# A change to a kernel

A Trainium2 kernel in Tile. Each change is traced through the code before it is run; then its result is given, and at the end why.

## The inputs

From the reference program:

~~~python
D_MODEL = 2048
BATCH = 1
SEQ = 256
DEPTH = 2
N_MIXERS = 2
N_HGRN_LAYERS = (DEPTH + N_MIXERS - 1) // N_MIXERS
N_NSA_LAYERS = DEPTH // N_MIXERS
RMS_EPS = 1e-6
HGRN_HEAD_DIM = 128
HGRN_HEADS = D_MODEL // HGRN_HEAD_DIM
HGRN_WIDTH = HGRN_HEADS * HGRN_HEAD_DIM
HGRN_CHUNK = 64
NSA_HEAD_DIM = 128
NSA_HEADS = D_MODEL // NSA_HEAD_DIM
NSA_KV_GROUPS = 4
NSA_HPG = NSA_HEADS // NSA_KV_GROUPS
NSA_WIDTH = NSA_HEADS * NSA_HEAD_DIM
NSA_KV_WIDTH = NSA_KV_GROUPS * NSA_HEAD_DIM
N_BRANCH = 3
CMP_BLOCK = 32
CMP_STRIDE = 16
SEL_BLOCK = 64
N_SELECT = 16
WINDOW = 512
PHI_HIDDEN = 128
Q_BLOCK = 32
NSA_PROJ_SIZES = (NSA_WIDTH,) + (NSA_KV_WIDTH,) * 6 + (NSA_HEADS * N_BRANCH, NSA_WIDTH)
NSA_PROJ = sum(NSA_PROJ_SIZES)
NUM_BUCKETS = 32
MAX_DISTANCE = 128
NEG_INF = -1e30
FORCE_SCORE = 1e9
kernel_name = "hybrid_hgrn2_nsa_interleaved"
_first_inputs = setup_inputs
_narrow_inputs = setup_inputs
~~~

The reference program's inputs, by name, type and shape:

~~~text
x: float32 [1, 256, 2048]
norm_gains: float32 [2, 2048]
final_gain: float32 [2048]
rel_bias: float32 [32, 16]
hgrn_lb: float32 [3, 2048]
hgrn_w_in: float32 [1, 2048, 8192]
hgrn_head_gain: float32 [1, 128]
hgrn_w_out: float32 [1, 2048, 2048]
nsa_w_in: float32 [1, 2048, 7216]
nsa_pe_k: float32 [1, 32, 128]
nsa_pe_v: float32 [1, 32, 128]
nsa_phi_k_w1: float32 [1, 4096, 128]
nsa_phi_k_b1: float32 [1, 128]
nsa_phi_k_w2: float32 [1, 128, 128]
nsa_phi_v_w1: float32 [1, 4096, 128]
nsa_phi_v_b1: float32 [1, 128]
nsa_phi_v_w2: float32 [1, 128, 128]
nsa_w_out: float32 [1, 2048, 2048]
~~~

## The kernel

This version passes the check below. Parts that the changes do not touch are left out, as marked.

~~~python
from contextlib import ExitStack
import concourse.bass as bass
import concourse.tile as tile
from concourse import mybir
from concourse._compat import with_exitstack
from concourse.masks import make_identity
F32 = mybir.dt.float32
F32R = mybir.dt.float32r
I32 = mybir.dt.int32
U32 = mybir.dt.uint32
AF = mybir.ActivationFunctionType
ALU = mybir.AluOpType
AX = mybir.AxisListType
P = 128
D = 2048
S = 256
KT = D // P
NH = 16
HD = 128
G = 4
EPS = 1e-6
NEG = -1e30
PIECE = 1024
RAW_BUFS = 6
SPLIT_BUFS = 5
LOAD_AHEAD = 8
SPLIT_AHEAD = 5
CMP_BLOCK = 32
CMP_STRIDE = 16
NCMP = (S - CMP_BLOCK) // CMP_STRIDE + 1
QSCALE = HD ** -0.5
BUCKETS = 32
T5_LO = [0, 1, 2, 3, 4, 5, 6, 7, 8, 9, 10, 11, 12, 13, 14, 15]
T5_LO += [min(n for n in range(16, 129) if n ** 16 >= 16 ** 16 * 8 ** k) for k in range(16)]
C_Q, C_KC, C_VC, C_KS, C_VS, C_KW, C_VW, C_GATE, C_Z = 0, 2048, 2560, 3072, 3584, 4096, 4608, 5120, 5168
@with_exitstack
def kernel_body(ctx: ExitStack, tc: tile.TileContext, x, norm_gains, final_gain, rel_bias,
# ... lines 38 to 41 left out
    out_rows = out[0]
    w_in1, w_out1, w_in2, w_out2 = hgrn_w_in[0], hgrn_w_out[0], nsa_w_in[0], nsa_w_out[0]
    const = ctx.enter_context(tc.tile_pool(name="const", bufs=1))
    dram = ctx.enter_context(tc.tile_pool(name="dram", bufs=1, space=bass.MemoryType.DRAM))
    raws = ctx.enter_context(tc.tile_pool(name="raws", bufs=RAW_BUFS))
    splits = ctx.enter_context(tc.tile_pool(name="splits", bufs=SPLIT_BUFS))
    psm = ctx.enter_context(tc.tile_pool(name="psm", bufs=4, space=bass.MemoryType.PSUM))
    psa = ctx.enter_context(tc.tile_pool(name="psa", bufs=4, space=bass.MemoryType.PSUM))
    ypool = ctx.enter_context(tc.tile_pool(name="ypool", bufs=1))
    ctx.enter_context(tc.manual_schedule())
    def main_bank():
        return psm.tile([P, 512], F32, tag="main", name="mainps")
    def aux_bank():
        return psa.tile([P, 512], F32, tag="aux", name="auxps")
    gn = const.tile([32, P], F32, name="gn")
    nc.scalar.dma_start(gn, norm_gains.rearrange("a (h d) -> (a h) d", d=P))
    ident = const.tile([P, P], F32, name="ident")
    make_identity(nc, ident)
    nc.scalar.activation(ident[:, 0:1], ident[:, 0:1], AF.Identity)
    mhalf = const.tile([P, 8], F32, name="mhalf")
    nc.gpsimd.memset(mhalf, -0.5)
    def rstd_of(dst, ssq, n):
        nc.gpsimd.tensor_scalar(dst, ssq, 1.0 / n, EPS, op0=ALU.mult, op1=ALU.add)
        nc.gpsimd.tensor_tensor(dst, dst, mhalf[:, :dst.shape[-1]], op=ALU.pow)
    def bcast_rows(dst, scaled, rstd):
        yield
        tp = aux_bank()
        for tt in range(2):
            nc.tensor.transpose(tp[:, tt * P:(tt + 1) * P], rstd[:, tt:tt + 1].to_broadcast([P, P]), ident)
        yield
        nc.vector.tensor_copy(dst, tp[:, :S])
        nc.vector.tensor_scalar(scaled, tp[:, :S], QSCALE, None, op0=ALU.mult)
    plan = []
    loaded, parts = {}, {}
    steps = []
    state = {"load": 0, "hi": 0, "lo": 0}
    def per_piece(ncols):
        return max(1, PIECE // ncols)
    def add_own(load, fn, done=None):
        plan.append((dict(load=load, fn=fn, done=done, before=None), None, bool(done)))
    def add_chunk(w, c0, ncols, kind, src, done=None, before=None, late=False, extra=None, cuts=None):
        n = max(1, PIECE // ncols)
        if cuts is None:
            cuts = [list(range(k, min(k + n, KT))) for k in range(0, KT, n)]
        ch = dict(w=w, c0=c0, n=ncols, kind=kind, src=src, done=done, before=before, late=late)
        for i, kts in enumerate(cuts):
            plan.append((ch, kts, i == len(cuts) - 1))
            for more in (extra or {}).get(i, ()):
                more()
    def emit_load(i):
        ch, kts, _ = plan[i]
        raw = raws.tile([P, PIECE], F32, tag="raw", name="raw")
        if ch is None or "load" in ch:
            (kts if ch is None else ch["load"])(raw)
            return raw
        n = ch["n"]
        nc.sync.dma_start(raw[:, :len(kts) * n].rearrange("p (k c) -> p k c", c=n),
                          ch["w"][kts[0] * P:(kts[-1] + 1) * P, ch["c0"]:ch["c0"] + n]
                          .rearrange("(k p) c -> p k c", p=P))
        return raw
    def emit_hi(i):
        ch, kts, _ = plan[i]
        raw = loaded.pop(i)
        if ch is None:
            return None
        m = PIECE if kts is None else len(kts) * ch["n"]
        hi = splits.tile([P, PIECE], F32R, tag="hi", name="hi")
        nc.scalar.copy(hi[:, :m], raw[:, :m])
        return raw, hi
    def emit_lo(i):
        ch, kts, _ = plan[i]
        if ch is None:
            return
        m = PIECE if kts is None else len(kts) * ch["n"]
        raw, hi = parts[i]
        lo = splits.tile([P, PIECE], F32R, tag="lo", name="lo")
        nc.vector.tensor_sub(lo[:, :m], raw[:, :m], hi[:, :m].bitcast(F32))
        if kts is None:
            parts[i] = hi, lo
            return
        parts[i] = [t[:, :m].rearrange("p (k c) -> p k c", c=ch["n"]) for t in (hi, lo)]
    def mm3(dst, ah, al, bh, bl, first, last):
        for n, (a, b) in enumerate(((ah, bh), (ah, bl), (al, bh))):
            nc.tensor.matmul(dst, a, b, start=first and n == 0, stop=last and n == 2, skip_group_check=True)
    def emit_products(i, between=None):
# ... lines 127 to 142 left out
        def feature_major(k, hv, lv):
            for f in range(n // P):
                fs = slice(f * P, (f + 1) * P)
                mm3(ch["ps"][f // 2][:, (f % 2) * S:(f % 2 + 1) * S], hv[:, fs], lv[:, fs],
                    ah[:, k, :], al[:, k, :], k == 0 and f % 2 == 0, k == KT - 1)
        def token_major(k, hv, lv, tts):
            for tt in tts:
                ts = slice(tt * P, (tt + 1) * P)
                mm3(ch["ps"][tt], ah[:, k, ts], al[:, k, ts], hv, lv, k == 0 and (tt == 0 or not ch["one"]),
                    k == KT - 1)
# ... lines 153 to 161 left out
        for j, k in enumerate(kts):
# ... lines 163 to 166 left out
            if j == 0 and between:
                between()
    def run(gen, delay=0):
        def late():
            for _ in range(2 * delay):
                yield
            yield from gen
        steps.append(late())
    def advance():
        for g in list(steps):
            try:
                next(g)
            except StopIteration:
                steps.remove(g)
    def drain():
        while steps:
            advance()
    def beyond(i, ahead):
        while ahead > 0 and i < len(plan):
            ahead -= plan[i][0] is not None
            i += 1
        return i
    def prefetch(i, ahead):
        n = len(plan)
        while state["hi"] < beyond(i, ahead):
            parts[state["hi"]] = emit_hi(state["hi"])
            state["hi"] += 1
        while state["lo"] < beyond(i, ahead - 1):
            emit_lo(state["lo"])
            state["lo"] += 1
        while state["load"] < min(n, i + LOAD_AHEAD, state["lo"] + RAW_BUFS):
            loaded[state["load"]] = emit_load(state["load"])
            state["load"] += 1
    def start_piece(i):
        while state["hi"] <= min(i, len(plan) - 1):
            j = state["hi"]
            ch, kts, _ = plan[j]
            if ch and ch["before"]:
                ch["before"](kts)
            prefetch(j, 1)
            while state["lo"] <= j:
                emit_lo(state["lo"])
                state["lo"] += 1
            prefetch(j, 0)
# ... lines 211 to 228 left out
    x1_dram = dram.tile([S, D], F32, name="x1_dram")
    brev_dram = dram.tile([P, NH, 384], F32, name="brev_dram")
    ctxs = {n: ExitStack() for n in ("xg", "start")}
    xgp = ctxs["xg"].enter_context(tc.tile_pool(name="xgp", bufs=1))
    xh = xgp.tile([P, KT, S], F32R, name="xh")
    xl = xgp.tile([P, KT, S], F32R, name="xl")
    yh = ypool.tile([P, KT, S], F32R, name="yh")
    yl = ypool.tile([P, KT, S], F32R, name="yl")
    rstd0 = const.tile([P, 2], F32, name="rstd0")
    rstd1 = const.tile([P, 2], F32, name="rstd1")
    rbc = const.tile([P, S], F32, name="rbc")
    rbcq = const.tile([P, S], F32, name="rbcq")
    pcol = const.tile([P, 2, P], F32, name="pcol")
    gcol = const.tile([P, 32], F32, name="gcol")
    lb = const.tile([P, NH], F32, name="lb")
    oml = const.tile([P, NH], F32, name="oml")
    masks = const.tile([P, 6, 32], U32, name="masks")
    rowmask = const.tile([P, 1], F32, name="rowmask")
    rb2 = rbc[:, None, :].to_broadcast([P, 2, S])
    rbq2 = rbcq[:, None, :].to_broadcast([P, 2, S])
    pair = lambda ap: ap.rearrange("p (a t) -> p a t", a=2)
    hgain = pcol[:, 0, 48:49]
    sp = ctxs["start"].enter_context(tc.tile_pool(name="start", bufs=1))
    xt = sp.tile([P, 2, D], F32, name="xt")
    ssqp = sp.tile([P, 2, 4], F32, name="ssqp")
    ssq = sp.tile([P, 2], F32, name="ssq")
    junk = sp.tile([P, 512], F32, name="junk")
    def load_x(c):
        cs = slice(c * 256, (c + 1) * 256)
        nc.sync.dma_start(xt[:, :, cs], x_rows[:, cs].rearrange("(t p) c -> p t c", p=P))
# ... lines 259 to 274 left out
    def norm_x():
        for _ in range(3):
            yield
        for c in range(4):
            for tt in range(2):
                nc.scalar.activation(junk, xt[:, tt, c * 512:(c + 1) * 512], AF.Square,
                                     accum_out=ssqp[:, tt, c:c + 1])
                yield
                yield
        nc.vector.reduce_sum(ssq, ssqp, axis=AX.X)
        rstd_of(rstd0, ssq, D)
    prow = sp.tile([P, 2, P], F32, name="prow")
    brev = const.tile([NH, 384], F32, name="brev")
    rb = sp.tile([BUCKETS, NH], F32, name="rb")
    def setup():
        si = sp.tile([P, 32], I32, name="si")
        ti = sp.tile([P, 32], I32, name="ti")
        nc.gpsimd.iota(si, pattern=[[0, 32]], base=0, channel_multiplier=1)
        nc.gpsimd.iota(ti, pattern=[[1, 32]], base=0, channel_multiplier=0)
        pidx = sp.tile([P, 1], F32, name="pidx")
        nc.gpsimd.iota(pidx, pattern=[[0, 1]], base=0, channel_multiplier=1, allow_small_or_imprecise_dtypes=True)
        thr = sp.tile([P, 7, 32], F32, name="thr")
        for l in range(7):
            nc.gpsimd.memset(thr[:, l], float(2 ** l // 2))
        bk = sp.tile([BUCKETS, 256], F32, name="bk")
# ... lines 300 to 303 left out
        for _ in range(6):
            yield
        nc.vector.tensor_scalar(si, si, 31, None, op0=ALU.bitwise_and)
        xi = sp.tile([P, 32], I32, name="xi")
        nc.vector.tensor_tensor(xi, si, ti, op=ALU.bitwise_xor)
        nc.vector.tensor_scalar(rowmask, pidx, float(CMP_BLOCK - 1), None, op0=ALU.is_ge)
        oneh = sp.tile([BUCKETS, 256], F32, name="oneh")
        nc.vector.tensor_scalar(oneh, bk, pidx[:BUCKETS], None, op0=ALU.is_equal)
        gt = sp.tile([P, 32], F32, name="gt")
        nc.vector.tensor_tensor(gt, ti, si, op=ALU.is_ge)
        xf = sp.tile([P, 32], F32, name="xf")
# ... lines 315 to 317 left out
        cg = sp.tile([P, 7, 32], F32, name="cg")
        nc.vector.tensor_tensor(cg, xf[:, None, :].to_broadcast([P, 7, 32]), thr, op=ALU.is_ge)
        nc.vector.tensor_mul(cg, cg, gt[:, None, :].to_broadcast([P, 7, 32]))
        mf = sp.tile([P, 6, 32], F32, name="mf")
# ... lines 322 to 326 left out
        pp = aux_bank()
# ... lines 328 to 335 left out
        lbm = sp.tile([P, NH], F32, name="lbm")
        lbe = sp.tile([P, 3, NH], F32, name="lbe")
# ... lines 338 to 342 left out
        lbs = sp.tile([P, NH], F32, name="lbs")
# ... lines 344 to 349 left out
    def store_bias():
        for i in range(4):
            hs = slice(4 * i, 4 * i + 4)
            nc.gpsimd.dma_start(brev_dram[:, hs].rearrange("p h j -> h p j"),
                                brev[hs, None, :].to_broadcast([4, P, 384]))
            for _ in range(4):
                yield
    HG = {}
    def f_of(s, ps):
        for a in range(2):
            HG["F", a] = HG["pool"].tile([P, 512], F32, tag=f"Fg{a}", name="Fg")
            HG["K", a] = HG["pool"].tile([P, 512], F32, tag=f"Kg{a}", name="Kg")
            nc.vector.tensor_mul(pair(HG["K", a]), pair(ps[a]), rb2)
# ... lines 363 to 379 left out
    def q_done(ps):
        for a in range(2):
            QQ = HG["pool"].tile([P, 2, 512], F32, tag=f"QQ{a}", name="QQ")
            nc.vector.tensor_mul(pair(QQ[:, 0]), pair(ps[a]), rbq2)
            HG["Q", a] = QQ
    def v_done(ps):
        vt = HG["pool"].tile([P, 2, 512], F32, tag="vt", name="vt")
        for tt in range(2):
            nc.scalar.activation(vt[:, tt], ps[tt], AF.Copy, scale=rstd0[:, tt:tt + 1])
        HG["v"] = vt
    def z_done(ps):
        sz = HG["pool"].tile([P, 2, 512], F32, tag="sz", name="sz")
        for tt in range(2):
            nc.scalar.activation(sz[:, tt], ps[tt], AF.Silu, scale=rstd0[:, tt:tt + 1])
        HG["z"] = sz
    def scores_of(a):
# ... lines 396 to 398 left out
        TT = HG["pool"].tile([P, 512], F32, tag="TT", name="TT")
        T, off = Fg, 0
# ... lines 401 to 403 left out
        for l, h in enumerate((1, 2, 4, 8, 16, 32, 64, 128)):
# ... lines 405 to 429 left out
            if h < 128:
# ... lines 431 to 436 left out
                if h < 64:
# ... lines 438 to 440 left out
                    T = Tn
# ... lines 442 to 459 left out
    def mix_of(s, a):
# ... lines 461 to 465 left out
        for hh in range(2):
# ... lines 467 to 471 left out
        oss = hg.tile([P, 4], F32, tag="oss", name="oss")
        rs = hg.tile([P, 4], F32, tag="rs", name="rs")
        y = hg.tile([P, 2, 2, P], F32, tag=f"y{a}", name="y")
        for tt in range(2):
# ... lines 476 to 481 left out
        for tt in range(2):
# ... lines 483 to 490 left out
        for hh in range(2):
# ... lines 492 to 496 left out
        nc.scalar.activation(dh, yt, AF.Identity, scale=hgain)
        yield
        nc.vector.scalar_tensor_tensor(dl, yt, hgain, dh.bitcast(F32), op0=ALU.mult, op1=ALU.subtract)
    def open_hg():
        drain()
        ctxs.pop("start").close()
        ctxs["hg"] = ExitStack()
        HG["pool"] = ctxs["hg"].enter_context(tc.tile_pool(name="hg", bufs=1))
        for a in range(2):
            HG["ST", a] = HG["pool"].tile([P, 2, 3, P], F32, name=f"ST{a}")
            nc.gpsimd.memset(HG["ST", a], 0.0)
            HG["S32", a] = HG["pool"].tile([P, 4, 32], F32, name=f"S32{a}")
            nc.gpsimd.memset(HG["S32", a], 0.0)
    X = (xh, xl)
    for s in range(4):
        def on_f(ps, s=s):
            if s == 0:
                open_hg()
            if s == 0:
                run(bcast_rows(rbc, rbcq, rstd0))
                run(store_bias(), 8)
            run(f_of(s, ps), 1 if s == 0 else 0)
        def on_q(ps):
            q_done(ps)
            run(scores_of(0))
            run(scores_of(1), 7)
        def on_z(ps, s=s):
            z_done(ps)
            run(mix_of(s, 0))
            run(mix_of(s, 1), 1)
        add_chunk(w_in1, 2048 + 512 * s, 512, "t", X, on_f, before=split_x if s == 0 else None,
                  cuts=[[0], [1]] + [[k, k + 1] for k in range(2, KT, 2)] if s == 0 else None)
        add_chunk(w_in1, 512 * s, 512, "t", X, on_q)
        add_chunk(w_in1, 4096 + 512 * s, 512, "n", X, v_done)
        add_chunk(w_in1, 6144 + 512 * s, 512, "n", X, on_z)
    ssq1 = const.tile([P, 2, 4], F32, name="ssq1")
    ssum = const.tile([P, 2], F32, name="ssum")
    tok = lambda ap, c0, n: ap[:, c0:c0 + n].rearrange("(t p) c -> p t c", p=P)
    res = {}
    def residual(name, ap, c0, n):
        return lambda: plan.append((None, residual_load(name, ap, c0, n), False))
    def residual_load(name, ap, c0, n):
        def load(raw):
            res[name] = raw[:, :2 * n].rearrange("p (t c) -> p t c", t=2)
            nc.sync.dma_start(res[name], tok(ap, c0, n))
        return load
    def x1_of(c, ps):
        x1p, xr = ctxs["x1p"], res["x", c]
        x1 = x1p.tile([P, 2, 512], F32, tag="x1", name="x1")
        sq = x1p.tile([P, 512], F32, tag="sq", name="sq")
        for tt in range(2):
# ... lines 548 to 551 left out
        for h in range(2):
            tp = aux_bank()
            tps.append(tp)
            for i in range(2):
                for tt in range(2):
                    c0 = (2 * h + i) * P
                    nc.tensor.transpose(tp[:, i * S + tt * P:i * S + (tt + 1) * P], x1[:, tt, c0:c0 + P], ident)
        yield
        ks = [4 * c + i for i in range(4)]
        srcs = [tps[i // 2][:, (i % 2) * S:(i % 2 + 1) * S] for i in range(4)]
        for k, src in zip(ks, srcs):
            nc.scalar.activation(xh[:, k, :], src, AF.Identity, scale=gcol[:, 16 + k:17 + k])
        yield
        for k, src in zip(ks, srcs):
            nc.vector.scalar_tensor_tensor(xl[:, k, :], src, gcol[:, 16 + k:17 + k], xh[:, k, :].bitcast(F32),
                                           op0=ALU.mult, op1=ALU.subtract)
        yield
        for tt in range(2):
            nc.scalar.activation(sq, x1[:, tt], AF.Square, accum_out=ssq1[:, tt, c:c + 1])
        if c == 3:
            yield
            yield
            nc.vector.reduce_sum(ssum, ssq1, axis=AX.X)
            rstd_of(rstd1, ssum, D)
            yield
            yield
            yield from bcast_rows(rbc, rbcq, rstd1)
    def on_x1(c):
        def done(ps):
            if c == 0:
                drain()
                ctxs.pop("hg").close()
                ctxs["x1c"] = ExitStack()
                ctxs["x1p"] = ctxs["x1c"].enter_context(tc.tile_pool(name="x1p", bufs=2))
            run(x1_of(c, ps))
        return done
    for c in range(4):
        add_chunk(w_out1, 512 * c, 512, "n", (yh, yl), on_x1(c),
                  extra={1: [residual(("x", c - 1), x_rows, 512 * (c - 1), 512)]} if c else None)
    NS = {}
    def open_ns():
        drain()
        ctxs.pop("x1p")
        ctxs.pop("x1c").close()
        ctxs["ns"] = ExitStack()
        NS["p2"] = ctxs["ns"].enter_context(tc.tile_pool(name="ns", bufs=2))
        n1 = ctxs["ns"].enter_context(tc.tile_pool(name="ns1", bufs=1))
        for name, shape in (("K", [P, G, 527]), ("Vs", [P, 2, 512]), ("Vw", [P, 2, 512]), ("Vc", [P, 2, G, P]),
                            ("gate", [P, 2, NH, 3]), ("w2k", [P, P]), ("w2v", [P, P]),
                            (("pTc", 0), [P, 2, P]), (("pTc", 1), [P, 2, P])):
            NS[name] = n1.tile(shape, F32, name=name if isinstance(name, str) else f"pTc{name[1]}")
        for name in ("Vc", ("pTc", 0), ("pTc", 1)):
            nc.gpsimd.memset(NS[name], 0.0)
        nc.gpsimd.dma_start(NS["w2k"], phi_k_w2[0])
        nc.gpsimd.dma_start(NS["w2v"], phi_v_w2[0])
    def kc_done(name, *args):
        def done(ps):
            if name == "kc":
                open_ns()
            kz = [NS["p2"].tile([P, 2, S], F32, tag="zs", name="kz") for _ in range(2)]
            for j in range(2):
                nc.vector.tensor_mul(kz[j], pair(ps[j]), rb2)
            run(compress(name, kz, *args))
        return done
    def compress(name, kz, pe0):
        ns = NS["p2"]
        kh = ns.tile([P, 66 * 16], F32R, tag="ot", name="kh")
        kl = ns.tile([P, 66 * 16], F32R, tag="ot", name="kl")
        pe = pcol[:, 1, pe0:pe0 + 32]
        srcs = [(slice(512 * j, 512 * j + 512), kz[j].rearrange("p a t -> p (a t)")) for j in range(2)]
        srcs.append((slice(1024, 1056), pe))
        yield
        for cs, src in srcs:
            nc.scalar.copy(kh[:, cs], src)
        yield
        yield
        for cs, src in srcs:
            nc.vector.tensor_sub(kl[:, cs], src, kh[:, cs].bitcast(F32))
        NS[name] = [t.rearrange("p (m q) -> p m q", q=16) for t in (kh, kl)]
    def compress_products(name, i):
        def products(wh, wl):
            if i == 0:
                NS[name, "ps"] = aux_bank()
            kh, kl = NS[name]
            wh, wl = (t.rearrange("p (a q c) -> p a q c", a=2, q=4) for t in (wh, wl))
            for q in range(4):
                mm3(NS[name, "ps"][:66, :256], kh[:, :, 4 * i + q], kl[:, :, 4 * i + q], wh[:, :, q, :], wl[:, :, q, :],
                    i == 0 and q == 0, i == 3 and q == 3)
        return products
    def phi(name, b1, finish):
        ns, ab = NS["p2"], NS[name, "ps"]
        abs_ = ns.tile([66, 256], F32, tag="abs", name="abs", bufs=1)
        nc.scalar.copy(abs_, ab[:66, :256])
        yield
        abt = aux_bank()
        for a in range(2):
            nc.tensor.transpose(abt[:, a * 66:(a + 1) * 66], abs_[:, a * P:(a + 1) * P], ident[:66, :66])
        yield
        bia = ns.tile([P, 1], F32, tag="bia", name="bia")
        nc.vector.tensor_add(bia, b1, abt[:, 64:65])
        nc.vector.tensor_add(bia, bia, abt[:, 66 + 65:66 + 66])
        hid = ns.tile([P, G, NCMP], F32, tag="hid", name="hid")
        av = abt[:, 0:64].rearrange("p (g m) -> p g m", g=G)
        bv = abt[:, 66:130].rearrange("p (g m) -> p g m", g=G)
        nc.vector.tensor_scalar(hid, av[:, :, :NCMP], bia, None, op0=ALU.add)
        nc.vector.tensor_add(hid, hid, bv[:, :, 1:])
        t1 = ns.tile([P, G, NCMP], F32, tag="gt1", name="gt1")
        nc.vector.tensor_mul(t1, hid, hid)
        nc.vector.tensor_scalar(t1, t1, 0.044715, 1.0, op0=ALU.mult, op1=ALU.add)
        nc.vector.tensor_mul(t1, t1, hid)
        yield
        yield
        nc.scalar.activation(t1, t1, AF.Sigmoid, scale=1.5957691216057308)
        yield
        yield
        nc.vector.tensor_mul(hid, hid, t1)
        yield
        cp = aux_bank()
        finish(cp, hid)
    def finish_k(cp, hid):
        nc.tensor.matmul(cp[:, :G * NCMP], NS["w2k"], hid.rearrange("p g n -> p (g n)"), start=True, stop=True)
        nc.vector.tensor_copy(NS["K"][:, :, 256:271], cp[:, :G * NCMP].rearrange("p (g n) -> p g n", g=G))
    def finish_v(cp, hid):
        for tt in range(2):
            rs = slice(32 * tt, 32 * tt + NCMP)
            for g in range(G):
                nc.tensor.matmul(cp[rs, g * P:(g + 1) * P], hid[:, g, :], NS["w2v"], start=True, stop=True,
                                 tile_position=(0, 32 * tt))
        for tt in range(2):
            rs = slice(32 * tt, 32 * tt + NCMP)
            nc.vector.tensor_copy(NS["Vc"][rs, tt].rearrange("p g d -> p (g d)"), cp[rs, :])
    def k_done(off):
        def done(ps):
            for j in range(2):
                nc.vector.tensor_mul(NS["K"][:, 2 * j:2 * j + 2, off:off + 256], pair(ps[j]), rb2)
        return done
    def vs_done(ps):
        for tt in range(2):
            nc.scalar.activation(NS["Vs"][:, tt], ps[tt], AF.Copy, scale=rstd1[:, tt:tt + 1])
    def vw_done(j):
        n = 280 if j == 0 else 232
        def done(ps):
            gate = NS["gate"]
            for tt in range(2):
                nc.scalar.activation(NS["Vw"][:, tt, 280 * j:280 * j + n], ps[tt][:, :n], AF.Copy,
                                     scale=rstd1[:, tt:tt + 1])
                if j == 1:
                    nc.scalar.activation(gate[:, tt].rearrange("p h c -> p (h c)"), ps[tt][:, 232:280], AF.Sigmoid,
                                         scale=rstd1[:, tt:tt + 1])
            if j == 1:
                NS["bias"] = {}
                for a in range(2):
                    get_bias(0, a)
                nc.vector.tensor_scalar(gate[:, 0, :, 0], gate[:, 0, :, 0], rowmask, None, op0=ALU.mult)
        return done
    def q_done1(g):
        def done(ps):
            qt = NS["p2"].tile([P, 4, S], F32, tag="qt", name="qt")
            for a in range(2):
                nc.vector.tensor_mul(qt[:, 2 * a:2 * a + 2], pair(ps[a]), rbq2)
            NS["q", g] = qt
            if g == 0:
                for n in range(G):
                    run(attend(n), 12 * n)
        return done
    def get_bias(g, a):
        b = NS["p2"].tile([P, 2, S], F32, tag="bias", name="bias", bufs=3)
        src = brev_dram[:, 4 * g + 2 * a:4 * g + 2 * a + 2, :]
        nc.gpsimd.dma_start(b, bass.AP(tensor=src.tensor, offset=src.offset + HD - 1,
                                       ap=[[NH * 384 - 1, P], [384, 2], [1, S]]))
        NS["bias"][a] = b
    def attend(g):
        ns, qt = NS["p2"], NS["q", g]
        K, Vs, Vw, Vc, gate = NS["K"], NS["Vs"], NS["Vw"], NS["Vc"], NS["gate"]
        gs = slice(g * P, (g + 1) * P)
        bias = NS["bias"]
        pT, L = {}, {}
        def logits(h):
            b1, b2 = aux_bank(), aux_bank()
            q0, q1 = qt[:, h, 0:128], qt[:, h, 128:256]
            nc.tensor.matmul(b1[:, 0:128], q0, K[:, g, 0:128], start=True, stop=True)
            nc.tensor.matmul(b2[:, 0:143], q0, K[:, g, 256:399], start=True, stop=True)
            nc.tensor.matmul(b2[:, 144:415], q1, K[:, g, 0:271], start=True, stop=True)
            nc.tensor.matmul(b1[:, 128:384], q1, K[:, g, 271:527], start=True, stop=True)
            l = ns.tile([P, 816], F32, tag="L", name="L")
            mx = ns.tile([P, 6], F32, tag="mx", name="mx")
            sm = ns.tile([P, 6], F32, tag="sm", name="sm")
            bi = bias[h // 2][:, h % 2]
            nc.gpsimd.memset(l[:, 263:288], 0.0)
            prt = ((1, b1[:, 0:128], bi[:, 128:256], l[:, 0:128]),
                   (0, b2[:, 0:7], bi[:, 159:256:16], l[:, 256:263]),
                   (2, b2[:, 15:143], bi[:, 128:256], l[:, 128:256]),
                   (4, b2[:, 144:400], bi, l[:, 304:560]),
                   (3, b2[:, 400:415], bi[:, 31:256:16], l[:, 288:303]),
                   (5, b1[:, 128:384], bi, l[:, 560:816]))
            L[h] = l, sm, prt, mx
        def biased(h):
            l, sm, prt, mx = L[h]
            for i, lg, b, dst in prt:
                nc.vector.tensor_tensor_reduce(out=dst, in0=lg, in1=b, op0=ALU.add, op1=ALU.max, scale=1.0,
                                               scalar=-3e38, accum_out=mx[:, i:i + 1])
            nc.vector.tensor_scalar(mx, mx, -1.0, None, op0=ALU.mult)
        def exps(h):
            l, sm, prt, mx = L[h]
            for i, lg, b, dst in prt:
                nc.scalar.activation(dst, dst, AF.Exp, bias=mx[:, i:i + 1], accum_out=sm[:, i:i + 1])
        def weigh(h):
            l, sm, prt, _ = L[h]
            sm3 = sm.rearrange("p (t c) -> p t c", t=2)
            nc.vector.reciprocal(sm, sm)
            nc.vector.tensor_mul(sm3, sm3, gate[:, :, 4 * g + h, :])
            for i, lg, b, dst in prt:
                if i in (4, 5):
                    nc.scalar.activation(dst, dst, AF.Copy, scale=sm[:, i:i + 1])
                else:
                    nc.vector.tensor_scalar(dst, dst, sm[:, i:i + 1], None, op0=ALU.mult)
        def transposes(h):
            l, _, _, _ = L.pop(h)
            a, hh = h // 2, h % 2
            if hh == 0:
                pT[a] = ns.tile([P, 6, 2, P], F32, tag="pT", name="pT")
            t1, t2 = aux_bank(), aux_bank()
            for i, c0 in enumerate((0, 128, 304, 432)):
                nc.tensor.transpose(t1[:, i * P:(i + 1) * P], l[:, c0:c0 + P], ident)
            for i, c0 in enumerate((560, 688)):
                nc.tensor.transpose(t2[:, i * P:(i + 1) * P], l[:, c0:c0 + P], ident)
            nc.tensor.transpose(t2[:47, 256:384], l[:, 256:303], ident)
            L["t", h] = t1, t2
        def evacuate(h):
            t1, t2 = L.pop(("t", h))
            a, hh = h // 2, h % 2
            nc.vector.tensor_copy(pT[a][:, 0:4, hh, :], t1.rearrange("p (a t) -> p a t", a=4))
            nc.scalar.copy(pT[a][:, 4:6, hh, :], t2[:, 0:256].rearrange("p (a t) -> p a t", a=2))
            nc.scalar.copy(NS["pTc", a][:47, hh, :], t2[:47, 256:384])
        def values(a, half):
            if half == 0:
                pT["o"] = aux_bank()
                if a == 0:
                    ot = ns.tile([P, 66 * 16], F32, tag="ot", name="ot")
                    pT["ot"] = ot[:, :1024].rearrange("p (h t c) -> p h t c", h=4, t=2)
                    NS["o", g] = ot[:, :1024].rearrange("p (a h t) -> p a h t", a=2, h=2)
            o, p, pc = pT["o"], pT[a], NS["pTc", a]
            vls = (((0, Vs[:, 0, gs], p[:, 0]), (0, Vw[:, 0, gs], p[:, 1]), (0, Vc[:, 0, g], pc)),
                   ((1, Vs[:, 0, gs], p[:, 2]), (1, Vs[:, 1, gs], p[:, 3]), (1, Vw[:, 0, gs], p[:, 4]),
                    (1, Vw[:, 1, gs], p[:, 5]), (1, Vc[:, 1, g], pc)))[half]
            for n, (tt, v, pp) in enumerate(vls):
                nc.tensor.matmul(o[:, tt * S:(tt + 1) * S], v, pp.rearrange("p h t -> p (h t)"),
                                 start=n == 0, stop=n == len(vls) - 1)
        def values_out(a):
            o = pT["o"]
            nc.scalar.copy(pT["ot"][:, 2 * a:2 * a + 2], o.rearrange("p (t h c) -> p h t c", t=2, h=2))
        turns = {}
        def at(slot, after, f, *a):
            turns.setdefault(2 * slot + after, []).append((f, a))
# ... lines 806 to 823 left out
    def z_done1(g):
        def done(ps):
            ov = NS.pop(("o", g))
            zs = [NS["p2"].tile([P, 2, S], F32, tag="zs", name="zs") for _ in range(2)]
            for a in range(2):
                nc.vector.tensor_mul(zs[a], pair(ps[a]), rb2)
            run(gated(g, zs, ov), 1)
        return done
    def gated(g, zs, ov):
        ks = [slice(4 * g + 2 * a, 4 * g + 2 * a + 2) for a in range(2)]
        for a in range(2):
            nc.scalar.activation(zs[a], zs[a], AF.Silu)
        yield
        yield
        for a in range(2):
            nc.vector.tensor_mul(zs[a], zs[a], ov[:, a])
        yield
        yield
        for a in range(2):
            nc.scalar.copy(yh[:, ks[a]], zs[a])
        yield
        yield
        for a in range(2):
            nc.vector.tensor_sub(yl[:, ks[a]], zs[a], yh[:, ks[a]].bitcast(F32))
    def w1_piece(name, w1, i, b1, finish):
        wv = w1[0].rearrange("(a q d) c -> d a q c", a=2, d=P)
        def load(raw):
            rv = raw.rearrange("p (a q c) -> p a q c", a=2, q=4)
            for a in range(2):
                nc.sync.dma_start(rv[:, a], wv[:, a, 4 * i:4 * i + 4])
        def done(_):
            run(phi(name, b1, finish))
        return lambda: add_own(load, compress_products(name, i), done if i == 3 else None)
    kw1 = lambda i: w1_piece("kc", phi_k_w1, i, pcol[:, 0, 49:50], finish_k)
    vw1 = lambda i: w1_piece("vc", phi_v_w1, i, pcol[:, 0, 50:51], finish_v)
    add_chunk(w_in2, C_KC, 512, "t", X, kc_done("kc", 0),
              extra={1: [residual(("x", 3), x_rows, 1536, 512)]})
    add_chunk(w_in2, C_VC, 512, "t", X, kc_done("vc", 32),
              extra={3 + i: [kw1(i)] for i in range(4)})
    add_chunk(w_in2, C_KS, 512, "t", X, k_done(0), extra={3 + i: [vw1(i)] for i in range(4)})
    add_chunk(w_in2, C_KW, 512, "t", X, k_done(271))
    add_chunk(w_in2, C_VS, 512, "n", X, vs_done)
    for j in range(2):
        add_chunk(w_in2, C_VW + 280 * j, 280, "n", X, vw_done(j))
    for kind, g in (("q", 0), ("q", 1), ("q", 2), ("z", 0), ("q", 3), ("z", 1), ("z", 2), ("z", 3)):
        if kind == "q":
            add_chunk(w_in2, C_Q + 512 * g, 512, "t", X, q_done1(g))
        else:
            add_chunk(w_in2, C_Z + 512 * g, 512, "t", X, z_done1(g))
    FN = {}
    def open_fin():
        drain()
        ctxs.pop("ns").close()
        ctxs.pop("xg").close()
        ctxs["fin"] = ExitStack()
        fin = ctxs["fin"].enter_context(tc.tile_pool(name="fin", bufs=1))
        for name, shape in (("x2", [P, 2, D]), ("fg", [P, D]), ("ssq", [P, 2, 4]), ("ss", [P, 2]), ("ms", [P, 2, 3]),
                            ("sq", [P, 512])):
            FN[name] = fin.tile(shape, F32, name="fin_" + name)
        nc.gpsimd.dma_start(FN["fg"], bass.AP(tensor=final_gain.tensor, offset=final_gain.offset,
                                              ap=[[0, P], [1, D]]))
    def x2_of(c, c0, n, ps):
        x2 = FN["x2"][:, :, c0:c0 + n]
        for tt in range(2):
            nc.vector.tensor_add(x2[:, tt], ps[tt], res["x1", c][:, tt])
        yield
        for tt in range(2):
            nc.scalar.activation(FN["sq"][:, :n], x2[:, tt], AF.Square, accum_out=FN["ssq"][:, tt, c:c + 1])
        yield
        for tt in range(2):
            nc.vector.tensor_mul(x2[:, tt], x2[:, tt], FN["fg"][:, c0:c0 + n])
        if c == 3:
            mean_so_far()
    def x2_done(c, c0, n):
        def done(ps):
            if c == 0:
                open_fin()
            run(x2_of(c, c0, n, ps))
        return done
    def finish(tt, ps):
        ms, x2, fg = FN["ms"][:, tt], FN["x2"][:, tt], FN["fg"]
        nc.vector.tensor_add(x2[:, 1792:], ps, res["x1", 4][:, tt])
        nc.vector.tensor_tensor_reduce(out=FN["sq"][:, :256], in0=x2[:, 1792:], in1=x2[:, 1792:], op0=ALU.mult,
                                       op1=ALU.add, scale=1.0 / D, scalar=ms[:, 0:1], accum_out=ms[:, 1:2])
        nc.gpsimd.tensor_tensor(ms[:, 2:3], ms[:, 1:2], mhalf[:, :1], op=ALU.pow)
        rows, rs = out_rows[tt * P:(tt + 1) * P], ms[:, 2:3]
        nc.scalar.activation(x2[:, 0:512], x2[:, 0:512], AF.Copy, scale=rs)
        nc.vector.tensor_scalar(x2[:, 512:1024], x2[:, 512:1024], rs, None, op0=ALU.mult)
        nc.scalar.dma_start(rows[:, 0:512], x2[:, 0:512])
        nc.sync.dma_start(rows[:, 512:1024], x2[:, 512:1024])
        nc.vector.tensor_scalar(x2[:, 1024:1792], x2[:, 1024:1792], rs, None, op0=ALU.mult)
        nc.vector.scalar_tensor_tensor(x2[:, 1792:], x2[:, 1792:], rs, fg[:, 1792:], op0=ALU.mult, op1=ALU.mult)
        nc.sync.dma_start(rows[:, 1024:], x2[:, 1024:])
    def mean_so_far():
        for tt in range(2):
            nc.vector.reduce_sum(FN["ss"][:, tt:tt + 1], FN["ssq"][:, tt], axis=AX.X)
            nc.vector.tensor_scalar(FN["ms"][:, tt, 0:1], FN["ss"][:, tt:tt + 1], 1.0 / D, EPS, op0=ALU.mult, op1=ALU.add)
    cols = [(0, 512), (512, 512), (1024, 512), (1536, 256), (1792, 256)]
    for c, (c0, n) in enumerate(cols):
        last = c == len(cols) - 1
        add_chunk(w_out2, c0, n, "n", (yh, yl), None if last else x2_done(c, c0, n), late=finish if last else False,
                  extra={1: [residual(("x1", c - 1), x1_dram, *cols[c - 1])]} if c else None)
    residual(("x1", 4), x1_dram, *cols[4])()
    nc.gpsimd.memset(prow, 0.0)
# ... lines 928 to 934 left out
    for c in range(8):
        load_x(c)
        for i in ((0, 1) if c == 0 else (c + 1,)):
            if i < RAW_BUFS:
                loaded[i] = emit_load(i)
    state["load"] = RAW_BUFS
# ... lines 941 to 951 left out
_INS = ['x', 'norm_gains', 'final_gain', 'rel_bias', 'hgrn_lb', 'hgrn_w_in', 'hgrn_head_gain', 'hgrn_w_out',
        'nsa_w_in', 'nsa_pe_k', 'nsa_pe_v', 'nsa_phi_k_w1', 'nsa_phi_k_b1', 'nsa_phi_k_w2',
        'nsa_phi_v_w1', 'nsa_phi_v_b1', 'nsa_phi_v_w2', 'nsa_w_out']
_OUTS = [((1, 256, 2048), 'float32')]
def kernel(**inputs):
# ... lines 957 to 963 left out
    for name in _INS:
        a = _np.ascontiguousarray(inputs[name])
        arrays[f"in_{name}_dram"] = a
        args.append(nc.dram_tensor(f"in_{name}_dram", a.shape, _mybir.dt.from_np(a.dtype), kind="ExternalInput").ap())
    for i, (shape, dtype) in enumerate(_OUTS):
        dt = _mybir.dt.from_np(_np.dtype(dtype))
        args.append(nc.dram_tensor(f"out_{i}_dram", shape, dt, kind="ExternalOutput").ap())
# ... lines 971 to 976 left out
~~~

## The check

Each version is built for the chip and then run in the instruction-level simulator with its race detector on. The run must end, and the outputs must be finite and agree with the reference within bounds. A version can fail by a data race, a semaphore race, a deadlock, NaN or inf, wrong values, a read of memory that it has not written, or a refusal by the build. The simulator fills memory that was never written with NaN and refuses most reads of bytes that still belong to an earlier tile. Tile gives a tile its slot at its first write; tiles of one tag take their slots in the order in which the code first writes them, while other ready work may be reordered; a deadlock over slots is found when the kernel is built. The race detector takes semaphore waits and drains, with what follows from them, as order. Queue order serves between TensorE's matmuls and transposes, except in the row-tile case below; on another engine it does not order a compute instruction's write after an earlier compute instruction's read, whatever the distance. It also counts as data races, when nothing orders them, two engines on one PSUM bank and 32-partition quadrant, reads included; two matmuls from different row tiles of one tiling mode into one bank and quadrant; and two Pool instructions in which different Q7 cores both read or both write the same 16 partitions, the cores being counted from each operand's start partition. A wait on an engine's compute instruction covers its earlier compute instructions. Most reads of SBUF or PSUM bytes last written under another tensor's name are refused, padding included.

## Change 1, to the kernel above

~~~diff
--- before.py
+++ after.py
@@ -21,10 +21,11 @@
 EPS = 1e-6
 NEG = -1e30
 PIECE = 1024
-RAW_BUFS = 6
-SPLIT_BUFS = 5
-LOAD_AHEAD = 8
-SPLIT_AHEAD = 5
+RAW_BUFS = 4
+SPLIT_BUFS = 4
+LOAD_AHEAD = 6
+SPLIT_AHEAD = 4
+BIAS_BUFS = 3
 CMP_BLOCK = 32
 CMP_STRIDE = 16
 NCMP = (S - CMP_BLOCK) // CMP_STRIDE + 1
@@ -596,12 +597,10 @@
         ctxs["ns"] = ExitStack()
         NS["p2"] = ctxs["ns"].enter_context(tc.tile_pool(name="ns", bufs=2))
         n1 = ctxs["ns"].enter_context(tc.tile_pool(name="ns1", bufs=1))
-        for name, shape in (("K", [P, G, 527]), ("Vs", [P, 2, 512]), ("Vw", [P, 2, 512]), ("Vc", [P, 2, G, P]),
-                            ("gate", [P, 2, NH, 3]), ("w2k", [P, P]), ("w2v", [P, P]),
-                            (("pTc", 0), [P, 2, P]), (("pTc", 1), [P, 2, P])):
-            NS[name] = n1.tile(shape, F32, name=name if isinstance(name, str) else f"pTc{name[1]}")
-        for name in ("Vc", ("pTc", 0), ("pTc", 1)):
-            nc.gpsimd.memset(NS[name], 0.0)
+        for name, shape in (("K", [P, G, 528]), ("Vs", [P, 2, 512]), ("Vw", [P, 2, 512]), ("Vc", [P, 512])):
+            NS[name] = [n1.tile(shape, F32R, name=name + part) for part in "hl"]
+        for name, shape in (("gate", [P, 2, NH, 3]), ("w2k", [P, P]), ("w2v", [P, P])):
+            NS[name] = n1.tile(shape, F32, name=name)
         nc.gpsimd.dma_start(NS["w2k"], phi_k_w2[0])
         nc.gpsimd.dma_start(NS["w2v"], phi_v_w2[0])
     def kc_done(name, *args):
@@ -650,7 +649,9 @@
         bia = ns.tile([P, 1], F32, tag="bia", name="bia")
         nc.vector.tensor_add(bia, b1, abt[:, 64:65])
         nc.vector.tensor_add(bia, bia, abt[:, 66 + 65:66 + 66])
-        hid = ns.tile([P, G, NCMP], F32, tag="hid", name="hid")
+        hid = ns.tile([P, G, NCMP + 1], F32, tag="hid", name="hid")
+        nc.gpsimd.memset(hid[:, :, NCMP:], 0.0)
+        hid_all, hid = hid, hid[:, :, :NCMP]
         av = abt[:, 0:64].rearrange("p (g m) -> p g m", g=G)
         bv = abt[:, 66:130].rearrange("p (g m) -> p g m", g=G)
         nc.vector.tensor_scalar(hid, av[:, :, :NCMP], bia, None, op0=ALU.add)
@@ -667,38 +668,53 @@
         nc.vector.tensor_mul(hid, hid, t1)
         yield
         cp = aux_bank()
-        finish(cp, hid)
+        finish(cp, hid_all)
+    def split_of(src, hi, lo, col=None):
+        for s_, h in zip(src, hi):
+            if col is None:
+                nc.scalar.copy(h, s_)
+            else:
+                nc.scalar.activation(h, s_, AF.Copy, scale=col[0])
+                col = col[1:] + col[:1]
+        yield
+        yield
+        for s_, h, l in zip(src, hi, lo):
+            if col is None:
+                nc.vector.tensor_sub(l, s_, h.bitcast(F32))
+            else:
+                nc.vector.scalar_tensor_tensor(l, s_, col[0], h.bitcast(F32), op0=ALU.mult, op1=ALU.subtract)
+                col = col[1:] + col[:1]
     def finish_k(cp, hid):
-        nc.tensor.matmul(cp[:, :G * NCMP], NS["w2k"], hid.rearrange("p g n -> p (g n)"), start=True, stop=True)
-        nc.vector.tensor_copy(NS["K"][:, :, 256:271], cp[:, :G * NCMP].rearrange("p (g n) -> p g n", g=G))
+        n = NCMP + 1
+        nc.tensor.matmul(cp[:, :G * n], NS["w2k"], hid.rearrange("p g n -> p (g n)"), start=True, stop=True)
+        run(split_of([cp[:, :G * n].rearrange("p (g n) -> p g n", g=G)], *([t[:, :, 256:272]] for t in NS["K"])))
     def finish_v(cp, hid):
-        for tt in range(2):
-            rs = slice(32 * tt, 32 * tt + NCMP)
+        rows = [slice(32 * tt, 32 * tt + NCMP) for tt in range(2)]
+        for tt, rs in enumerate(rows):
             for g in range(G):
-                nc.tensor.matmul(cp[rs, g * P:(g + 1) * P], hid[:, g, :], NS["w2v"], start=True, stop=True,
+                nc.tensor.matmul(cp[rs, g * P:(g + 1) * P], hid[:, g, :NCMP], NS["w2v"], start=True, stop=True,
                                  tile_position=(0, 32 * tt))
-        for tt in range(2):
-            rs = slice(32 * tt, 32 * tt + NCMP)
-            nc.vector.tensor_copy(NS["Vc"][rs, tt].rearrange("p g d -> p (g d)"), cp[rs, :])
+        run(split_of([cp[rs] for rs in rows], *([t[rs] for rs in rows] for t in NS["Vc"])))
     def k_done(off):
         def done(ps):
+            ks = [NS["p2"].tile([P, 2, S], F32, tag="zs", name="ks") for _ in range(2)]
             for j in range(2):
-                nc.vector.tensor_mul(NS["K"][:, 2 * j:2 * j + 2, off:off + 256], pair(ps[j]), rb2)
+                nc.vector.tensor_mul(ks[j], pair(ps[j]), rb2)
+            run(split_of(ks, *([t[:, 2 * j:2 * j + 2, off:off + 256] for j in range(2)] for t in NS["K"])))
         return done
     def vs_done(ps):
-        for tt in range(2):
-            nc.scalar.activation(NS["Vs"][:, tt], ps[tt], AF.Copy, scale=rstd1[:, tt:tt + 1])
+        run(split_of(ps, *([t[:, tt] for tt in range(2)] for t in NS["Vs"]),
+                     [rstd1[:, tt:tt + 1] for tt in range(2)]))
     def vw_done(j):
         n = 280 if j == 0 else 232
         def done(ps):
             gate = NS["gate"]
-            for tt in range(2):
-                nc.scalar.activation(NS["Vw"][:, tt, 280 * j:280 * j + n], ps[tt][:, :n], AF.Copy,
-                                     scale=rstd1[:, tt:tt + 1])
-                if j == 1:
+            run(split_of([p[:, :n] for p in ps], *([t[:, tt, 280 * j:280 * j + n] for tt in range(2)] for t in NS["Vw"]),
+                         [rstd1[:, tt:tt + 1] for tt in range(2)]))
+            if j == 1:
+                for tt in range(2):
                     nc.scalar.activation(gate[:, tt].rearrange("p h c -> p (h c)"), ps[tt][:, 232:280], AF.Sigmoid,
                                          scale=rstd1[:, tt:tt + 1])
-            if j == 1:
                 NS["bias"] = {}
                 for a in range(2):
                     get_bias(0, a)
@@ -706,44 +722,48 @@
         return done
     def q_done1(g):
         def done(ps):
-            qt = NS["p2"].tile([P, 4, S], F32, tag="qt", name="qt")
+            qs = [NS["p2"].tile([P, 2, S], F32, tag="zs", name="qs") for _ in range(2)]
             for a in range(2):
-                nc.vector.tensor_mul(qt[:, 2 * a:2 * a + 2], pair(ps[a]), rbq2)
-            NS["q", g] = qt
+                nc.vector.tensor_mul(qs[a], pair(ps[a]), rbq2)
+                run(q_split(g, a, qs[a]), 1 + 2 * a)
             if g == 0:
                 for n in range(G):
-                    run(attend(n), 12 * n)
+                    run(attend(n), 12 * n + 2)
         return done
+    def q_split(g, a, q):
+        NS["q", g, a] = [NS["p2"].tile([P, 2, S], F32R, tag="q" + part, name="q" + part, bufs=3) for part in "hl"]
+        yield from split_of([q], *([t] for t in NS["q", g, a]))
     def get_bias(g, a):
-        b = NS["p2"].tile([P, 2, S], F32, tag="bias", name="bias", bufs=3)
+        b = NS["p2"].tile([P, 2, S], F32, tag="bias", name="bias", bufs=BIAS_BUFS)
         src = brev_dram[:, 4 * g + 2 * a:4 * g + 2 * a + 2, :]
         nc.gpsimd.dma_start(b, bass.AP(tensor=src.tensor, offset=src.offset + HD - 1,
                                        ap=[[NH * 384 - 1, P], [384, 2], [1, S]]))
         NS["bias"][a] = b
     def attend(g):
-        ns, qt = NS["p2"], NS["q", g]
-        K, Vs, Vw, Vc, gate = NS["K"], NS["Vs"], NS["Vw"], NS["Vc"], NS["gate"]
+        ns, gate = NS["p2"], NS["gate"]
         gs = slice(g * P, (g + 1) * P)
         bias = NS["bias"]
         pT, L = {}, {}
         def logits(h):
             b1, b2 = aux_bank(), aux_bank()
-            q0, q1 = qt[:, h, 0:128], qt[:, h, 128:256]
-            nc.tensor.matmul(b1[:, 0:128], q0, K[:, g, 0:128], start=True, stop=True)
-            nc.tensor.matmul(b2[:, 0:143], q0, K[:, g, 256:399], start=True, stop=True)
-            nc.tensor.matmul(b2[:, 144:415], q1, K[:, g, 0:271], start=True, stop=True)
-            nc.tensor.matmul(b1[:, 128:384], q1, K[:, g, 271:527], start=True, stop=True)
-            l = ns.tile([P, 816], F32, tag="L", name="L")
+            kh, kl = (t[:, g] for t in NS["K"])
+            sw = lambda k: bass.AP(tensor=k.tensor, offset=k.offset, ap=[list(k.ap[0]), [272, 2], [1, P]])
+            for tt, dst, of, first in ((0, b1[:, 0:256], sw, True), (1, b2[:, 0:272], lambda k: k[:, 0:272], True),
+                                       (0, b2[:, 272:288], lambda k: k[:, 256:272], False),
+                                       (1, b1[:, 256:512], lambda k: k[:, 272:528], False)):
+                qh, ql = (t[:, h % 2, tt * P:(tt + 1) * P] for t in NS["q", g, h // 2])
+                mm3(dst, qh, ql, of(kh), of(kl), first, True)
+            l = ns.tile([P, 816], F32, tag="L", name="L", bufs=1)
             mx = ns.tile([P, 6], F32, tag="mx", name="mx")
             sm = ns.tile([P, 6], F32, tag="sm", name="sm")
             bi = bias[h // 2][:, h % 2]
             nc.gpsimd.memset(l[:, 263:288], 0.0)
             prt = ((1, b1[:, 0:128], bi[:, 128:256], l[:, 0:128]),
-                   (0, b2[:, 0:7], bi[:, 159:256:16], l[:, 256:263]),
-                   (2, b2[:, 15:143], bi[:, 128:256], l[:, 128:256]),
-                   (4, b2[:, 144:400], bi, l[:, 304:560]),
-                   (3, b2[:, 400:415], bi[:, 31:256:16], l[:, 288:303]),
-                   (5, b1[:, 128:384], bi, l[:, 560:816]))
+                   (0, b2[:, 272:279], bi[:, 159:256:16], l[:, 256:263]),
+                   (2, b1[:, 128:256], bi[:, 128:256], l[:, 128:256]),
+                   (4, b2[:, 0:256], bi, l[:, 304:560]),
+                   (3, b2[:, 256:271], bi[:, 31:256:16], l[:, 288:303]),
+                   (5, b1[:, 256:512], bi, l[:, 560:816]))
             L[h] = l, sm, prt, mx
         def biased(h):
             l, sm, prt, mx = L[h]
@@ -769,20 +789,23 @@
             l, _, _, _ = L.pop(h)
             a, hh = h // 2, h % 2
             if hh == 0:
-                pT[a] = ns.tile([P, 6, 2, P], F32, tag="pT", name="pT")
+                pT[a] = [ns.tile([P, 7, 2, P], F32R, tag="p" + part, name="p" + part, bufs=1) for part in "hl"]
             t1, t2 = aux_bank(), aux_bank()
             for i, c0 in enumerate((0, 128, 304, 432)):
                 nc.tensor.transpose(t1[:, i * P:(i + 1) * P], l[:, c0:c0 + P], ident)
-            for i, c0 in enumerate((560, 688)):
+            for i, c0 in enumerate((560, 688, 256)):
                 nc.tensor.transpose(t2[:, i * P:(i + 1) * P], l[:, c0:c0 + P], ident)
-            nc.tensor.transpose(t2[:47, 256:384], l[:, 256:303], ident)
             L["t", h] = t1, t2
         def evacuate(h):
             t1, t2 = L.pop(("t", h))
             a, hh = h // 2, h % 2
-            nc.vector.tensor_copy(pT[a][:, 0:4, hh, :], t1.rearrange("p (a t) -> p a t", a=4))
-            nc.scalar.copy(pT[a][:, 4:6, hh, :], t2[:, 0:256].rearrange("p (a t) -> p a t", a=2))
-            nc.scalar.copy(NS["pTc", a][:47, hh, :], t2[:47, 256:384])
+            ph, pl = pT[a]
+            srcs = ((t1.rearrange("p (a t) -> p a t", a=4), slice(0, 4)),
+                    (t2[:, 0:384].rearrange("p (a t) -> p a t", a=3), slice(4, 7)))
+            for t, ks in srcs:
+                nc.scalar.copy(ph[:, ks, hh, :], t)
+            for t, ks in srcs:
+                nc.vector.tensor_sub(pl[:, ks, hh, :], t, ph[:, ks, hh, :].bitcast(F32))
         def values(a, half):
             if half == 0:
                 pT["o"] = aux_bank()
@@ -790,13 +813,15 @@
                     ot = ns.tile([P, 66 * 16], F32, tag="ot", name="ot")
                     pT["ot"] = ot[:, :1024].rearrange("p (h t c) -> p h t c", h=4, t=2)
                     NS["o", g] = ot[:, :1024].rearrange("p (a h t) -> p a h t", a=2, h=2)
-            o, p, pc = pT["o"], pT[a], NS["pTc", a]
-            vls = (((0, Vs[:, 0, gs], p[:, 0]), (0, Vw[:, 0, gs], p[:, 1]), (0, Vc[:, 0, g], pc)),
-                   ((1, Vs[:, 0, gs], p[:, 2]), (1, Vs[:, 1, gs], p[:, 3]), (1, Vw[:, 0, gs], p[:, 4]),
-                    (1, Vw[:, 1, gs], p[:, 5]), (1, Vc[:, 1, g], pc)))[half]
-            for n, (tt, v, pp) in enumerate(vls):
-                nc.tensor.matmul(o[:, tt * S:(tt + 1) * S], v, pp.rearrange("p h t -> p (h t)"),
-                                 start=n == 0, stop=n == len(vls) - 1)
+            o = pT["o"]
+            Vs, Vw, Vc = NS["Vs"], NS["Vw"], NS["Vc"]
+            blocks = ((Vs, 0, 0), (Vw, 0, 1)) if half == 0 else ((Vs, 0, 2), (Vs, 1, 3), (Vw, 0, 4), (Vw, 1, 5))
+            dst = o[:, half * S:(half + 1) * S]
+            for n, (v, st, i) in enumerate(blocks):
+                mm3(dst, *(t[:, st, gs] for t in v), *(t[:, i].rearrange("p h t -> p (h t)") for t in pT[a]),
+                    half == 0 and n == 0, False)
+            rs = slice(32 * half, 32 * half + NCMP)
+            mm3(dst, *(t[rs, gs] for t in Vc), *(t[rs, 6].rearrange("p h t -> p (h t)") for t in pT[a]), False, True)
         def values_out(a):
             o = pT["o"]
             nc.scalar.copy(pT["ot"][:, 2 * a:2 * a + 2], o.rearrange("p (t h c) -> p h t c", t=2, h=2))
~~~

### Trace

1. Hunks in order.
- Constants: `RAW_BUFS` 6 to 4, `SPLIT_BUFS` 5 to 4, `LOAD_AHEAD` 8 to 6, `SPLIT_AHEAD` 5 to 4, new `BIAS_BUFS` 3.
- `open_ns`: `K` becomes a hi/lo pair of F32R `[P, G, 528]` tiles; `Vs`, `Vw` and `Vc` become pairs; `pTc` and the three memsets go.
- `phi`: `hid` gains a zeroed 16th column per group.
- `split_of` added; `finish_k` writes K 256:272; `finish_v` writes Vc rows 0:15 and 32:47.
- `k_done`, `vs_done`, `vw_done`: splits through `run`; tag "zs" gets new users.
- `q_done1`, `q_split`: tags "qh" and "ql", three slots each; attend delays +2.
- `logits`: three-term products and a new bank layout; tag "L" with one slot.
- `transposes`, `evacuate`: tags "ph" and "pl", seven blocks, third transpose of full width.
- `values`: mm3, with Vc products over 15 partitions.

2. Prefetch. The startup loop does `if i < RAW_BUFS: loaded[i] = emit_load(i)`, so loads 0 to 3 are emitted, then `state["load"] = RAW_BUFS` is 4. Later loads are capped by `state["lo"] + RAW_BUFS`, so at lo=0 the limit is 4 and at lo=1 it is 5. The constants agree with each other. A residual piece advances `lo` at once while its raw slot waits for its consumer; the next load waits on the sync queue, which carries no reader of that slot. That closes for the residuals at plan position 1 of a chunk, whose consumer is launched when the previous chunk ends.

3. Space in phase ns, per partition. K: 2·8448 − 8432 = +8464. Vs and Vw: +4096 each. Vc: 0. pTc: −2048. q: 12288 − 8192 = +4096. L: −3264. pT: 14336 − 12288 = +2048. hid: +32. Sum +17520. Raws −8192 and splits −8192. Net growth is 1136 bytes before padding, and the full total cannot be formed. Small growth, left there.

4. `hid`. The tile is `[P, 4, 16]`; the memset writes column 15 and the arithmetic writes 0:15. `hid.rearrange("p g n -> p (g n)")` gives 64 contiguous columns, all written. `finish_k` gets 64 columns in `cp`, and `split_of` writes `t[:, :, 256:272]` of both K parts. Column 271 then holds w2k times zero. Covered.

5. Who writes K? Layout per group according to `logits`: selection keys 0:256, compressed 256:272, window 272:528. `k_done` writes `t[:, 2 * j:2 * j + 2, off:off + 256]`. The callers are in the printed part that no hunk touches: `k_done(0)` and `add_chunk(w_in2, C_KW, 512, "t", X, k_done(271))`. With off=0 the columns are 0:256. With off=271 they are 271:527. The tile was widened from 527 to 528 and `finish_k` moved to 16 columns, but does the window offset move to 272 anywhere? No hunk alters that call, and `off` is used unmodified in the new body. So column 527 of each group has no writer in either Kh or Kl.

6. Is column 527 read? `logits` runs `(1, b1[:, 256:512], lambda k: k[:, 272:528], False)`, and `mm3` reads `of(kh)` and `of(kl)` over all 256 columns. For g=0 that is flat columns 272 to 527; for g=3, 1856 to 2111. In each case the last column is the one without a writer. The memsets in `open_ns` covered only Vc and pTc and are gone, so nothing pre-fills K. The neighbouring group does not help: group 1 column 0 is flat 528. The first head of group 0 therefore reads it. The region lies in pools opened after `hg` and `x1p` closed, so the bytes are either another tile's or unwritten; both are refused reads.

7. The same offset also shifts data. The `sw` pattern has steps `[272, 2], [1, P]`, reading 0:128 and 272:400. Window key t sits at 271+t, so column 272 holds key 1. Even with column 527 filled, window scores would pair key t+1 with the bias of key t. Column 271 of each K part also takes window key 0 over the zero pad. That yields wrong values, but after the unwritten read.

8. Logits banks. b1: 0:256 from q0, 256:512 from q1, full 512 columns. b2: 0:272 and 272:288. The first product in each bank has start; the others have `first` False, so clear bits cause overwrite on disjoint columns. PSUM accumulation, per the Trainium skill's page on PSUM, clears bits for the whole bank on the first matmul only. The slices in `prt` match: 272:279 is 7 wide, 256:271 is 15 wide.

9. Transposes. The third one is now `l[:, 256:384]`. Writers in that range: 256:263 from prt 0, 263:288 from the memset, 288:303 from prt 3, 304:384 from prt 4. Column 303 has none. Before the change the read ended at 303, exclusive. So the L tile also has an unwritten column read by TensorE, landing in row 47 of t2[:, 256:384], which `evacuate` copies to ph and pl. Does it reach `values`? `rs` is 0:15 or 32:47, so row 47 is not consumed there. The read itself is still one of unwritten bytes. It is independent of step 5 and comes later in the same head.

10. Vc. Rows 0:15 and 32:47 are written by `finish_v`, and `values` reads exactly these, so dropping the memset is sound. Half 1 has operands starting on partition 32, a different row tile from half 0 into the same bank o. Twelve full-array matmuls of half 1 stand between them. Whether the detector takes these as order is not stated; a possible data race, later than step 6.

11. Slots. "zs" has two slots; each pair's readers are emitted by steps launched at the same chunk end. For q, the later split has a delay of 3, six yields, then two more, and a chunk has eight pieces. The number of advances per piece stands in left-out lines. With "L" at one slot, `biased(h+1)` on VectorE must be emitted after `weigh(h)`; the `at(...)` slots are in left-out lines of attend. Both remain open without evidence of a cycle.

12. Operand legality. F32R moving widths are 256, 272 and 16, all even; the split writes are 4-byte and element aligned; GpSimd's memsets touch only `hid` and `l` in SBUF. No refusal follows from the printed lines.

13. Ranking. Certain on every schedule: the read of K column 527 in the first `logits`, since `k_done(271)` ends at 526 while the read goes to 527. Next the read of L column 303, then the shifted window scores. A slot deadlock or a row-tile race is only possible. The forecast is a refused read of unwritten or stale bytes in the first attention head.

Verdict before the run: it reads memory that it has not written, or goes out of bounds (chance of passing: 3 in 100).

### Result

The version read memory that it had not written, or went out of bounds.

~~~text
RuntimeError: Attempt to read data for sbuf tensor Kh_5809 (id: 643) accessed memory that's partially uninitialized
~~~

## Trying a fix

Steps 5 and 6 found it: `Kh` in the message is the hi tile of `NS["K"]`, partly uninitialized at column 527, because `k_done(271)` was left behind. The window must start at 272. Step 9's column 303 is also without a writer; `memset` can reach it.

~~~diff
--- before.py
+++ after.py
@@ -758,5 +758,5 @@
             sm = ns.tile([P, 6], F32, tag="sm", name="sm")
             bi = bias[h // 2][:, h % 2]
-            nc.gpsimd.memset(l[:, 263:288], 0.0)
+            nc.gpsimd.memset(l[:, 263:304], 0.0)
             prt = ((1, b1[:, 0:128], bi[:, 128:256], l[:, 0:128]),
                    (0, b2[:, 272:279], bi[:, 159:256:16], l[:, 256:263]),
@@ -887,5 +887,5 @@
               extra={3 + i: [kw1(i)] for i in range(4)})
     add_chunk(w_in2, C_KS, 512, "t", X, k_done(0), extra={3 + i: [vw1(i)] for i in range(4)})
-    add_chunk(w_in2, C_KW, 512, "t", X, k_done(271))
+    add_chunk(w_in2, C_KW, 512, "t", X, k_done(272))
     add_chunk(w_in2, C_VS, 512, "n", X, vs_done)
     for j in range(2):
~~~

The writers now tile all 528 columns of each group, and window scores meet their own biases. Column 303 is zero; the `memset` also covers 288:303, which `biased` overwrites later, an overlap that Tile orders. No size changes. The main risk is a fault that the first one hid: in `values` the two Vc products sit on different row tiles of one bank, with full-array products between them. Passing is more likely than not. Chance of passing: 68 in 100.

The patched version failed with a data race.

~~~text
PsumBankConflict: PSUM bank conflict (core 0): PE WRITE(auxps_7883) and the earlier PE WRITE(auxps_7883) both use PSUM bank 7, partitions 0-31, and nothing orders them: the earlier instruction is PE instruction #5234 and engine PE is only synchronized with PE instructions through #5189. PSUM collision: two Tensor Engine matmuls from different row tiles (stationary operands at SBUF partitions 0 and 32, tiling mode 32x128) write the same PSUM bank quadrant (partitions 0-127 and 0-127) without ordering. The PE array runs different row tiles of one tiling mode concurrently; on trn2 this is NRT error 1004 (PSUM_COLLISION) at 4 or more fp32 columns per matmul and silently wrong sums at 1-2 columns. Order the two with a semaphore wait, or put them on different banks. (neuron-cc's scheduler fences such pairs, in a pass concourse does not run; Tile serializes the accesses to each PSUM bank.)
[cut]
~~~

### A second try, on top of the first

The uninitialized read is gone; a second fault that it hid now shows, and the first try left it in place. Both writes go to `auxps_7883` in bank 7, from operands at partitions 0 and 32, mode 32x128: the two Vc products of `values`, whose `rs` is 0:15 and then 32:47. PE instruction #5234 is the earlier one, and PE is synchronized only through #5189; the full-array products between them are not a wait. The change set this off by cutting the operands to `t[rs, ...]`. A repair has to supply a wait. Copying half 0 out before half 1 writes makes TensorE wait for ScalarE, which has waited for #5234. Separate Vc blocks would take more SBUF, a second bank another of four aux slots.

~~~diff
--- before.py
+++ after.py
@@ -815,4 +815,6 @@
                     NS["o", g] = ot[:, :1024].rearrange("p (a h t) -> p a h t", a=2, h=2)
             o = pT["o"]
+            if half == 1:
+                values_out(a, 0)
             Vs, Vw, Vc = NS["Vs"], NS["Vw"], NS["Vc"]
             blocks = ((Vs, 0, 0), (Vw, 0, 1)) if half == 0 else ((Vs, 0, 2), (Vs, 1, 3), (Vw, 0, 4), (Vw, 1, 5))
@@ -823,7 +825,7 @@
             rs = slice(32 * half, 32 * half + NCMP)
             mm3(dst, *(t[rs, gs] for t in Vc), *(t[rs, 6].rearrange("p h t -> p (h t)") for t in pT[a]), False, True)
-        def values_out(a):
-            o = pT["o"]
-            nc.scalar.copy(pT["ot"][:, 2 * a:2 * a + 2], o.rearrange("p (t h c) -> p h t c", t=2, h=2))
+        def values_out(a, t=1):
+            o = pT["o"][:, t * S:(t + 1) * S]
+            nc.scalar.copy(pT["ot"][:, 2 * a:2 * a + 2, t], o.rearrange("p (h c) -> p h c", h=2))
         turns = {}
         def at(slot, after, f, *a):
~~~

Tile keeps two engines on one bank in order even at disjoint columns, so half 1 waits for the copy of half 0, and the next tile in that bank waits for the second copy. Clear written-bits stay clear under a ScalarE read. No tile grows. The new risk is that `ot` is first written earlier, at `values(0, 1)`; if its slot still waits for a later `gated`, the build deadlocks. The left-out turns likely leave room, so passing is likely. Chance of passing: 80 in 100.

The patched version passed the check.

The run confirms the three mends together, with no slot deadlock; the patched version was not run on a chip. The last try guessed at left-out turns. Its sentence that a repair has to supply a wait is too strict: the message also allows putting the two products on different banks. It cures the race but orders more than needed: half 1's full-array products, which need no such wait, now follow the copy too. One copy of both halves becomes two copies.

## Why change 1 failed

Two rules of the check decide. Bytes that were never written may not be read by a matmul; before the change, a 527-column tile read as `K[:, g, 271:527]` kept to this. Zeroing the last column would have removed the refusal only, with the window scores still shifted by one key.

Queue order between TensorE instructions does not hold across row tiles of one tiling mode in one bank and quadrant. Full-array products in between supply no wait. Before the change `Vc` and the weights were multiplied over all 128 partitions, so both halves of `values` used the full array.

A chip would be harmed by the first fault, by the code (not run): the last score of `b1[:, 256:512]` would come from stale bytes and enter the softmax, and the other window scores would be paired with the bias of the preceding key. For the second fault the message gives error 1004 where row tiles run concurrently; whether the two Vc products would do so with the full-array products between them was not run.

The trace in hindsight. Steps 5 and 6 decided the first failure. Step 10 had the second one: it left open whether the twelve full-array products count as order, and the run shows that they do not. Its "is not stated" is false: the check says that queue order between TensorE instructions does not serve across row tiles, and the products in between add only queue order. Step 13 ranked that race as "only possible", too low, since it was the next failure.

The first run got as far as a simulator read, so the build had accepted space, operands and slots of the failing version. That settles what steps 3 and 11 left open there, and bears out step 12; the pass shows that the patched version also builds, with `ot` first written earlier. The shift of step 7 is absent from the patched version. No message names the column 303 of step 9; its mend went in with the first patch, so no run shows that read refused.

To carry over. When a packed tile is widened and its readers' column offsets move, recompute the written range of every writer from its call sites, including calls that the diff leaves alone, and compare it with each read to the last column. When products shrink to a few partitions, check which row tiles of one tiling mode then share a PSUM bank and quadrant, and what wait stands between them.
